# A change to a kernel

A Trainium2 kernel in raw Bass. Each change is traced through the code before it is run; then its result is given, and at the end why.

## The inputs

From the reference program:

~~~python
D_MODEL = 1024
BATCH = 1
SEQ = 128
DEPTH = 2
DEC_BATCH = 1
DEC_SEQ = 256
PAST_LEN = 128
GRID_W = 64
CHUNK = 128
Q_BLOCK = 128
SGU_GROUPS = 4
SGU_WIDTH = 256
MLA_HEADS = 4
MLA_Q_LORA = 256
MLA_KV_LORA = 128
MLA_NOPE = 64
MLA_ROPE = 32
MLA_V = 64
NA_HEADS = 4
NA_HEAD_DIM = 64
NA_WIN_ROWS = 8
NA_WIN_COLS = 16
DIFF_HEADS = 4
DIFF_QK_DIM = 64
DIFF_V_DIM = 2 * DIFF_QK_DIM
N_BRANCHES = 4
PEER_HEADS = 8
PEER_N_KEYS = 128
PEER_N_EXPERTS = PEER_N_KEYS * PEER_N_KEYS
PEER_KEY_DIM = 256
PEER_TOPK = 16
PEER_TOKEN_BLOCK = 128
ROPE_THETA = 10000.0
LN_EPS = 1e-6
NEG_BIG = -1e30
DEEPNORM_ALPHA = (2 * DEPTH) ** 0.25
DEEPNORM_BETA = (8 * DEPTH) ** -0.25
SPLITS = (SGU_WIDTH, SGU_WIDTH,
          MLA_Q_LORA, MLA_KV_LORA, MLA_ROPE,
          NA_HEADS * NA_HEAD_DIM, NA_HEADS * NA_HEAD_DIM, NA_HEADS * NA_HEAD_DIM,
          DIFF_HEADS * 2 * DIFF_QK_DIM, DIFF_HEADS * 2 * DIFF_QK_DIM, DIFF_HEADS * DIFF_V_DIM)
IN_WIDTH = sum(SPLITS)
~~~

The reference program's inputs, by name, type and shape:

~~~text
x_prompt: float32 [1, 128, 1024]
x_sample: float32 [1, 256, 1024]
cache_mla_ckv: float32 [1, 2, 128, 128]
cache_mla_krope: float32 [1, 2, 128, 32]
cache_na_k: float32 [1, 2, 128, 4, 64]
cache_na_v: float32 [1, 2, 128, 4, 64]
cache_diff_k: float32 [1, 2, 128, 4, 128]
cache_diff_v: float32 [1, 2, 128, 4, 128]
c: float32 [1, 1024]
c_ctx: float32 [1024]
w_mod: float32 [2, 1024, 6144]
b_mod: float32 [2, 6144]
w_in: float32 [2, 1024, 3232]
sgu_norm_g: float32 [2, 256]
sgu_w: float32 [2, 4, 128, 128]
sgu_b: float32 [2, 4, 128]
mla_q_norm_g: float32 [2, 256]
mla_w_uq: float32 [2, 256, 384]
mla_kv_norm_g: float32 [2, 128]
mla_w_ukv: float32 [2, 128, 512]
na_rpb: float32 [2, 4, 15, 31]
diff_lambda_q1: float32 [2, 64]
diff_lambda_k1: float32 [2, 64]
diff_lambda_q2: float32 [2, 64]
diff_lambda_k2: float32 [2, 64]
diff_norm_g: float32 [2, 128]
w_branch_a: float32 [2, 256, 1024]
w_branch_b: float32 [2, 256, 1024]
w_branch_c: float32 [2, 256, 1024]
w_branch_d: float32 [2, 512, 1024]
w_gate: float32 [2, 1024, 4096]
b_gate: float32 [2, 4096]
w_out: float32 [2, 1024, 1024]
ln1_g: float32 [2, 1024]
ln1_b: float32 [2, 1024]
peer_w_q: float32 [2, 1024, 2048]
peer_subkeys: float32 [2, 8, 2, 128, 128]
peer_u: float32 [2, 16384, 1024]
peer_v: float32 [2, 16384, 1024]
ln2_g: float32 [2, 1024]
ln2_b: float32 [2, 1024]
~~~

## The kernel

This version passes the check below. Parts that the changes do not touch are left out, as marked.

~~~python
from contextlib import ExitStack
import math
import numpy as np
import concourse.bass as bass
from concourse import mybir
F32 = mybir.dt.float32
I32 = mybir.dt.int32
U32 = mybir.dt.uint32
ALU = mybir.AluOpType
ACT = mybir.ActivationFunctionType
AX = mybir.AxisListType
P = 128
D = 1024
KD = D // P
DEPTH = 2
NT = 3
NTOK = NT * P
GRID_W = 64
EPS = 1e-6
ALPHA = (2 * DEPTH) ** 0.25
HEADS = 4
NOPE, ROPE, MV = 64, 32, 64
MQK = NOPE + ROPE
NA_D = 64
DQK, DV = 64, 128
PH, TOPK, NKEYS = 8, 16, 128
NEXP = NKEYS * NKEYS
# ... lines 28 to 30 left out
NEG_BIG = -1e30
LOWEST = -3.0e38
IN_W = 3232
AU, AV, CQ, CKV, KR, NQ, NK, NV, DQ, DK, DVO = 0, 256, 512, 768, 896, 928, 1184, 1440, 1696, 2208, 2720
C_CKV, C_KR, C_NK, C_NV, C_DK, C_DV, C_W = 0, 128, 160, 416, 672, 1184, 1696
OUT_A, OUT_B, OUT_C, OUT_D, OUT_W = 0, 256, 512, 768, 1280
R_SG, R_KVG, R_DG, R_LAM, R_L1G, R_L1B, R_L2G, R_L2B, R_W = 0, 256, 384, 512, 768, 1792, 2816, 3840, 4864
C_BM, C_BG, C_SB, C_QG, C_LI, C_EO, C_LO, COLS = 0, 48, 80, 84, 86, 88, 89, 90
K_ID, K_ON, K_MA, K_IO, K_C16, K_S16, K_C32, K_S32, K_W = 0, 128, 256, 512, 528, 560, 592, 656, 720
W_SLOT = 4 * 512
W_RING = 4
TT_FIRST = [0, 3, 7, 11]
B_NQ, B_NK, B_DQ, B_DK, TT_BLOCKS = 3, 5, 7, 11, 15
TT_SRC = [[CQ, CQ + 128, CKV], [NQ, NQ + 128, NK, NK + 128],
          [DQ + 128 * i for i in range(4)], [DK + 128 * i for i in range(4)]]
TT_CACHE = {0: [(2, C_CKV)], 1: [(2, C_NK), (3, C_NK + 128)], 3: [(i, C_DK + 128 * i) for i in range(4)]}
HEAD_LIST = [(t, kind, h) for kind in "BCD" for t in range(NT) for h in range(HEADS)]
# ... lines 48 to 50 left out
P_BUFS = 6
# ... lines 52 to 54 left out
def spread(ap, axis, n):
    shape = list(ap.shape)
    shape[axis] = n
    return ap.broadcast_to(shape)
# ... lines 59 to 64 left out
def branch_items(b):
    ot = [("ot", b, k) for k in range(BRANCH_K[b])]
    out = []
    for half in range(2):
        gates = [("gate", b, 4 * half + n) for n in range(4)]
        products = [("br", b, 4 * half + n) for n in range(4)]
        if half == 0:
            out += {0: ot, 3: gates + ot}.get(b, ot + gates) + products
        else:
            out += gates + products
    if b == 3:
        out[len(out) // 2:len(out) // 2] = [("gb", i, q) for i in (0, 1) for q in range(2)]
    return out
def middle_order():
    per = len(HEAD_LIST) // 3
    mods = [[4, 5], [6, 7, 8], [9, 10, 11]]
    last = 0
    for w in range(len(HEAD_LIST) + HEAD_LAG + 1):
        p = min(w // per, 2)
        i = w - p * per
        scores, rest = head_step(w)
        if i == 0:
# ... lines 87 to 96 stand in the diff
        yield from share[i]
        yield from rest
MOD_FIRST = [("mod", 0)] + [x for j in range(1, 4) for x in (("mod", j), ("modt", j - 1))] + [("modt", 3)]
def plan_items():
    out = [(x, "v") for x in MOD_FIRST]
    out += [(("hT", t, q), "av"[q]) for t in range(NT) for q in range(2)]
    out += [(("proj", j, t), "a" if j == 0 or (j + t) % 2 else "v") for j in range(7) for t in range(NT)]
    out += [(x, "a") for x in GATES_FIRST]
    out += [(("sgu", t), "v") for t in range(NT)]
    out += [(("tt", t, g), "v" if g == 0 else "a") for t in range(4) for g in range(4) if t < NT or g in TT_CACHE]
    out += [(("mq", t), "v") for t in range(NT)]
    out += [(("kv", b), "a") for b in range(4)]
# ... lines 109 to 114 stand in the diff
        else:
            out.append((it, "v" if it[0] in ("o", "br", "mod", "modt") else "a"))
    out += [(("mix", j, t), "v") for j in range(2) for t in range(NT)]
    out += [(("h2T", t, q), "av"[q]) for t in range(NT) for q in range(2)]
# ... lines 119 to 123 left out
ITEMS = plan_items()
INDEX = {name: n for n, (name, _) in enumerate(ITEMS)}
EVAC_BY = [who for _, who in ITEMS]
EVAC_COUNT = [sum(w == who for w in EVAC_BY[:n + 1]) for n, who in enumerate(EVAC_BY)]
TOPK_PIECES = 15
BEST_PIECE = 11
# ... lines 130 to 138 stand in the diff
        SLOTS += [("small",)]
    elif _name[0] == "gate" and _name[2] % 4 == 0:
        SLOTS += [("gate", _name[1], _name[2] // 4, k) for k in range(2)]
    elif _name[0] == "br" and _name[2] % 4 == 0:
        SLOTS += [("branch", _name[1], _name[2] // 4)]
SLOTS += [("out", j, k) for j in range(2) for k in range(2)]
# ... lines 145 to 151 stand in the diff
def build(nc, a, outs):
    with ExitStack() as ctx:
        def sb(name, words, dt=F32):
            return ctx.enter_context(nc.sbuf_tensor(name, [P, words], dt))
        def sem(name):
            s = ctx.enter_context(nc.semaphore(name))
            return s
        x = sb("x", NT * D)[:, :].rearrange("p (t d) -> p t d", t=NT)
        hT = sb("hT", KD * NTOK)[:, :].rearrange("p (k n) -> p k n", k=KD)
        rows = sb("rows", R_L1G)
# ... lines 162 to 168 stand in the diff
        stat = sb("stat", 256)
        psum = ctx.enter_context(nc.psum_tensor("psum", [P, 8, 512], F32))
        ident = consts[:, K_ID:K_ID + P]
        ones = consts[:, K_ON:K_ON + P]
        WORK = 31744
        work = sb("work", WORK)
# ... lines 175 to 177 left out
        proj = region(0, NT * IN_W).rearrange("p (t n) -> p t n", t=NT)
# ... lines 179 to 189 left out
        cache = region(o, C_W)
# ... lines 191 to 193 left out
        PB = region(o, P_BUFS * 384).rearrange("p (r n) -> p r n", r=P_BUFS)
# ... lines 195 to 205 left out
        S = [region(at, 2048).rearrange("p (c n) -> p c n", c=16) for at in (0, WORK - 4096, WORK - 2048)]
# ... lines 207 to 224 left out
        i16 = sb("i16", 256, U32)[:, :].rearrange("p (c k) -> p c k", c=16)
        bi = sb("bi", 256, U32)[:, :].rearrange("p (r n) -> p r n", r=2)
        gates = sb("gates", NT * KSEL)
        experts = sb("experts", NT * KSEL + 8, I32)
        exslot = sb("exslot", 8, I32)
        dots = sb("dots", 8)
# ... lines 231 to 237 stand in the diff
        sems = {n: sem(n) for n in names}
        w_ready = [sem(f"w_ready{i}") for i in range(W_RING)]
        gotU = [sem(f"gotU{i}") for i in range(8)]
        gotV = [sem(f"gotV{i}") for i in range(8)]
# ... lines 242 to 244 left out
        loaded, psum_full, dve_evac, act_evac = (sems[n] for n in names[:4])
        def bank(name):
            return psum[:, INDEX[name] % 8, :]
        def full(eng, name):
            eng.wait_ge(psum_full, INDEX[name] + 1)
        def evacuated(eng, name):
            n = INDEX[name]
            if EVAC_BY[n] == "p":
                eng.wait_ge(sems["probs_ready"], ROW_OF[name[1:]] + 1)
            else:
                eng.wait_ge(dve_evac if EVAC_BY[n] == "v" else act_evac, EVAC_COUNT[n])
# ... lines 256 to 260 left out
        with nc.Block() as block:
            @block.sync
            def _(sp):
                for t in range(NT):
                    src = a["x_prompt"][0] if t == 0 else a["x_sample"][0, (t - 1) * P:t * P, :]
                    sp.dma_start(x[:, t, :], src).then_inc(setup_loaded, 16)
                sp.dma_start(consts[:, :], a["consts"]).then_inc(setup_loaded, 16)
                sp.dma_start(silu, a["cond"]).then_inc(setup_loaded, 16)
                sp.wait_ge(setup_loaded, 80)
            @block.scalar
            def _(act):
                act.wait_ge(setup_loaded, 80)
                nc.scalar.activation(silu, silu, ACT.Silu).then_inc(setup_done, 1)
            @block.tensor
            def _(pe):
                pe.wait_ge(setup_done, 2)
            @block.vector
            def _(dve):
# ... lines 279 to 281 left out
            def _(pool):
                pool.wait_ge(setup_done, 2)
        nc.all_engine_barrier()
        with nc.Fori(0, DEPTH) as l:
            with nc.Block() as block:
# ... lines 287 to 297 stand in the diff
                    for n, s in enumerate(SLOTS):
                        if n >= W_RING:
                            full(sp, last_item(SLOTS[n - W_RING]))
                        base = (n % W_RING) * W_SLOT
                        ready = w_ready[n % W_RING]
                        kind = s[0]
                        if kind == "small":
                            sp.dma_start(wring[:, base:base + S_W],
                                         a["small"][lay].rearrange("a p n -> p (a n)")).then_inc(ready, 16)
                        elif kind == "sub":
                            sp.dma_start(wring[:, base:base + W_SLOT],
                                         a["subT"][lay].rearrange("a p n -> p (a n)")).then_inc(ready, 16)
                        elif kind == "branch":
                            dst = wring[:, base:base + W_SLOT].rearrange("p (k n) -> p k n", k=4)[:, 0:BRANCH_K[s[1]], :]
                            sp.dma_start(dst, cols_of("w_branch_" + "abcd"[s[1]], 512 * s[2], 512, 0, BRANCH_K[s[1]])).then_inc(ready, 16)
                        else:
# ... lines 314 to 317 left out
                            sp.dma_start(dst, cols_of(name, col, width, 4 * s[-1], 4)).then_inc(ready, 16)
                    sp.wait_ge(sems["ln1_done"], 1)
                    sp.dma_start(lnrows, a["rows"][lay, R_L2G:R_W].broadcast_to([P, 2 * D])).then_inc(loaded, 16)
                    for t in range(NT):
                        sp.wait_ge(sems["x_ready"], t + 1)
                        dst = outs[0][0] if t == 0 else outs[1][0, (t - 1) * P:t * P, :]
                        sp.dma_start(dst, x[:, t, :]).then_inc(sems["stored"], 16)
                    sp.wait_ge(sems["stored"], 16 * (NT + 6))
                @block.tensor
                def _(pe):
                    def slot(s, k):
                        n = SLOT_OF[s]
                        pe.wait_ge(w_ready[n % W_RING], 16 * (n // W_RING + 1))
                        base = (n % W_RING) * W_SLOT
                        return wring[:, base:base + W_SLOT].rearrange("p (k n) -> p k n", k=k)
                    def room(name):
                        if INDEX[name] >= 8:
                            evacuated(pe, ITEMS[INDEX[name] - 8][0])
                        return bank(name)
                    def mod_item(it):
                        j = it[1]
                        out = room(it)
                        if it[0] == "mod":
                            w = [slot(("mod", j, k), 4) for k in range(2)]
                            for k in range(KD):
# ... lines 343 to 353 stand in the diff
                        out = room(("gb", i, q))
                        pe.wait_ge(sems["diag_ready"], 2 * i + q + 1)
                        nc.tensor.matmul(out, ones, diag[:, :], start=True, stop=True).then_inc(psum_full, 1)
                    def transposed(kind, src, ready, count):
                        for t in range(NT):
                            pe.wait_ge(ready, count + t)
                            for q in range(2):
                                out = room((kind, t, q))
                                for k in range(4):
                                    last = nc.tensor.transpose(out[:, k * P:(k + 1) * P],
                                                               src[:, t, (4 * q + k) * P:(4 * q + k + 1) * P], ident)
                                last.then_inc(psum_full, 1)
                    transposed("hT", xn, sems["xn_ready"], 1)
# ... lines 367 to 409 left out
                    small = slot(("small",), 1)[:, 0, :]
                    pe.wait_ge(sems["norms_ready"], 1)
# ... lines 412 to 435 left out
                    for b in range(4):
                        nc.tensor.matmul(room(("kv", b)), TT[:, 2, b * P:(b + 1) * P], small[:, S_UKV:S_UKV + 512],
                                         start=True, stop=True).then_inc(psum_full, 1)
                    for t in range(NT):
                        out = room(("mqt", t))
                        evacuated(pe, ("mq", t))
                        for h in range(HEADS):
                            last = nc.tensor.transpose(out[0:MQK, h * P:(h + 1) * P], MQ[:, t, h * MQK:(h + 1) * MQK], ident)
                        last.then_inc(psum_full, 1)
                    for b in range(4):
                        out = room(("mkt", b))
                        evacuated(pe, ("kv", b))
                        pe.wait_ge(sems["kb_ready"], 1)
                        for h in range(HEADS):
                            last = nc.tensor.transpose(out[0:MQK, h * P:(h + 1) * P], KB[:, b, h, :], ident)
                        last.then_inc(psum_full, 1)
# ... lines 452 to 458 stand in the diff
                            branch_item(it)
                            continue
                        w = it[1]
# ... lines 462 to 466 left out
                        if it[0] == "s":
                            if kind == "B":
                                q, k = MQT[0:MQK, h, t * P:(t + 1) * P], MKT[0:MQK, h, k0:k0 + nk]
                            elif kind == "C":
                                lo = 64 * (h % 2)
                                q, k = TT[lo:lo + 64, B_NQ + h // 2, t * P:(t + 1) * P], TT[lo:lo + 64, B_NK + h // 2, k0:k0 + nk]
                            else:
                                lo = 64 * it[2]
# ... lines 475 to 511 left out
                    transposed("h2T", xn2, sems["xn_ready"], NT + 1)
# ... lines 513 to 541 left out
                                                        start=True, stop=True)
                            last.then_inc(psum_full, 1)
                @block.scalar
                def _(act):
# ... lines 546 to 552 stand in the diff
                    def shift_scale(kind, t, q, sh, sc):
                        full(act, (kind, t, q))
                        evacuated(act, ("modt", 3 if kind == "hT" else 11))
                        for k in range(4):
                            n = 4 * q + k
                            last = nc.scalar.activation(hT[:, n, t * P:(t + 1) * P], bank((kind, t, q))[:, k * P:(k + 1) * P],
                                                        ACT.Identity, bias=modT[:, sh + n, cond[t]:cond[t] + 1],
                                                        scale=modT[:, sc + n, cond[t]:cond[t] + 1])
                        taken(last)
                    sq = [0]
                    def square_roots(width, scale):
                        sq[0] += 1
                        act.wait_ge(sems["sqin"], sq[0])
                        nc.scalar.activation(stat[:, 16:16 + width], stat[:, 0:width], ACT.Sqrt,
                                             bias=cols[:, C_EO:C_EO + 1], scale=scale).then_inc(sems["sqout"], 1)
                    square_roots(NT, 1.0)
                    for t in range(NT):
                        shift_scale("hT", t, 0, 0, 8)
                    for j in range(7):
                        width = min(512, IN_W - 512 * j)
                        for t in range(NT):
                            name = ("proj", j, t)
                            if EVAC_BY[INDEX[name]] != "a":
                                continue
                            full(act, name)
                            taken(nc.scalar.activation(proj[:, t, 512 * j:512 * j + width], bank(name)[:, 0:width],
                                                       ACT.Gelu if j == 0 else ACT.Copy))
                    square_roots(3 * NT, 1.0)
                    def branch_item(it):
# ... lines 582 to 585 left out
                        full(act, it)
                        if it[0] == "ot":
                            if n == 0 and b >= 2:
                                full(act, ("o", 12 * b - 1))
                            taken(nc.scalar.copy(outT[b][:, n, :], bank(it)[:, 0:NTOK]))
                        elif it[0] == "gate":
                            i = 8 * b + n
                            if 4 <= i < 12:
                                evacuated(act, ("br", 0, i - 4))
                            elif i >= 12:
                                act.wait_ge(sems["merge_done"], i - 11)
                            else:
                                act.wait_ge(sems["bias_ready"], 1)
                            nc.scalar.activation(sg[:, n % 4, :], bank(it)[:, 0:NTOK], ACT.Exp, scale=-1.0,
                                                 bias=cols[:, C_BG + i:C_BG + i + 1]).then_inc(sems["sigmoid_exp"], 1)
                            act.wait_ge(sems["sigmoid_exp"], i + 1)
                            taken(nc.scalar.add(sg[:, n % 4, :], sg[:, n % 4, :], 1.0))
                    for it in GATES_FIRST:
                        branch_item(it)
# ... lines 605 to 611 stand in the diff
                    for t in range(4):
                        for g in range(1, 4):
                            if t == NT and g not in TT_CACHE:
                                continue
                            name = ("tt", t, g)
                            full(act, name)
                            lo = 2 if (t == NT and g == 1) else 0
                            b0 = TT_FIRST[g]
                            taken(nc.scalar.copy(TT[:, b0 + lo:b0 + 4, t * P:(t + 1) * P],
                                                 bank(name)[:, lo * P:512].rearrange("p (b n) -> p b n", n=P)))
                    for b in range(4):
                        full(act, ("kv", b))
                        src = bank(("kv", b)).rearrange("p (h n) -> p h n", h=HEADS)
                        nc.scalar.copy(KB[:, b, :, 0:NOPE], src[:, :, 0:NOPE])
                        taken(nc.scalar.copy(VB[:, b, :].rearrange("p (h n) -> p h n", h=HEADS), src[:, :, NOPE:NOPE + MV]))
                    for b in range(4):
                        full(act, ("mkt", b))
# ... lines 629 to 635 stand in the diff
                            continue
                        w = it[1]
                        t, kind, h = HEAD_LIST[w]
                        nk = P * len(key_blocks(t))
                        if it[0] == "s":
                            r = ROW_OF[(w, it[2])]
                            if r >= P_BUFS:
                                full(act, ("pt", ROWS[r - P_BUFS][0]))
                            act.wait_ge(sems["negmax_ready"], r + 1)
                            if kind == "C" and t:
                                c = sum(1 for q_ in HEAD_LIST[:w] if q_[1] == "C" and q_[0])
                                src, scale = nbs[:, c % 2, 0:nk], 1.0
                            else:
                                src, scale = bank(it)[:, 0:nk], (MQK if kind == "B" else 64) ** -0.5
                            ins = nc.scalar.activation(PB[:, r % P_BUFS, 0:nk], src, ACT.Exp, bias=stat[:, 64 + r:65 + r],
                                                       scale=scale, accum_out=stat[:, 112 + r:113 + r])
                            ins.then_inc(sems["probs_ready"], 1)
# ... lines 653 to 659 left out
                    act.dma_start(lnrows, a["rows"][lay, R_L1G:R_L2G].broadcast_to([P, 2 * D])).then_inc(loaded, 16)
# ... lines 661 to 705 left out
                def _(dve):
                    cond = [0, 1, 1]
                    steps = [0]
                    dve_step = sems["dve_step"]
                    def step(ins):
                        steps[0] += 1
                        ins.then_inc(dve_step, 1)
                    def sync():
                        dve.wait_ge(dve_step, steps[0])
# ... lines 715 to 717 left out
                    def taken(ins):
                        return ins.then_inc(dve_evac, 1)
                    sq = [0]
                    def roots(width):
                        sync()
                        sq[0] += 1
                        dve.sem_inc(sems["sqin"], 1)
                        dve.wait_ge(sems["sqout"], sq[0])
# ... lines 726 to 732 left out
                        sync()
                        link(nc.vector.bn_aggr(bn[:, 36 + 2 * slot_:38 + 2 * slot_], part))
                        step(nc.vector.tensor_copy(stat[:, slot_:slot_ + 1], bn[:, 37 + 2 * slot_:38 + 2 * slot_]))
                    def normalised(dst, ts, ready):
# ... lines 737 to 761 stand in the diff
                                if (i, q) == (0, 0):
                                    evacuated(dve, ("modt", 11))
                                else:
                                    full(dve, ("gb", (2 * i + q - 1) // 2, (2 * i + q - 1) % 2))
                                base = 16 if i < 2 else 40
                                for k in range(4):
# ... lines 768 to 780 stand in the diff
                        for k in range(4):
                            n = 4 + k
                            last = nc.vector.tensor_scalar(hT[:, n, t * P:(t + 1) * P], bank((kind, t, 1))[:, k * P:(k + 1) * P],
                                                           modT[:, sc + n, cond[t]:cond[t] + 1],
                                                           modT[:, sh + n, cond[t]:cond[t] + 1], ALU.mult, ALU.add)
# ... lines 786 to 791 stand in the diff
                            name = ("proj", j, t)
                            if EVAC_BY[INDEX[name]] == "v":
                                full(dve, name)
                                taken(nc.vector.tensor_copy(proj[:, t, 512 * j:512 * j + width], bank(name)[:, 0:width]))
                    all_evacuated(dve, [("proj", j, t) for j in range(7) for t in range(NT)])
                    for t in range(NT):
                        mean_var(t, proj[:, t, AV:AV + 256], 256)
                        for i, (c, width) in enumerate([(CQ, 256), (CKV, 128)]):
                            n = 3 + 3 * i + t
                            mean_var(n, proj[:, t, c:c + width], width)
                            sync()
                            link(nc.vector.scalar_tensor_tensor(out=stat[:, n:n + 1], in0=bn[:, 36 + 2 * n:37 + 2 * n],
                                                                scalar=bn[:, 36 + 2 * n:37 + 2 * n],
                                                                in1=bn[:, 37 + 2 * n:38 + 2 * n], op0=ALU.mult, op1=ALU.add))
# ... lines 806 to 819 left out
                    dve.sem_inc(sems["new_ready"], 1)
# ... lines 821 to 839 left out
                    dve.sem_inc(sems["norms_ready"], 1)
# ... lines 841 to 848 left out
                    dve.sem_inc(sems["lam_in"], 1)
# ... lines 850 to 874 left out
                    dve.sem_inc(sems["kb_ready"], 1)
                    hold = nbs.rearrange("p r n -> p (r n)")
                    for t in range(NT):
# ... lines 878 to 882 left out
                        else:
                            sync()
                            step(nc.vector.tensor_copy(dst[:, :, 0:NOPE], src[:, :, 0:NOPE]))
                            taken(rotate(dst[:, :, NOPE:MQK], src[:, :, NOPE:MQK], t, HEADS, 16, K_C16, K_S16))
                            evacuated(dve, ("mq", t))
                    for t in range(NT):
                        full(dve, ("mqt", t))
                        taken(nc.vector.tensor_copy(MQT[0:MQK, :, t * P:(t + 1) * P],
                                                    bank(("mqt", t))[0:MQK, :].rearrange("p (h n) -> p h n", h=HEADS)))
                    negmax = sems["negmax_ready"]
                    def branch_item(it):
                        b, n = it[1:]
                        evacuated(dve, ("gate", b, n))
                        link(nc.vector.reciprocal(sg[:, n % 4, :], sg[:, n % 4, :]))
                        full(dve, it)
                        dst = mergedT[:, n, :] if b == 0 else sg[:, n % 4, :]
                        taken(nc.vector.tensor_tensor(dst, bank(it)[:, 0:NTOK], sg[:, n % 4, :], ALU.mult))
                        if b:
                            evacuated(dve, it)
# ... lines 902 to 908 stand in the diff
                            branch_item(it)
                            continue
                        if it[0] in ("ot", "gate"):
                            continue
# ... lines 913 to 915 left out
                        if it[0] == "s":
                            r = ROW_OF[(w, it[2])]
                            full(dve, it)
                            nm = stat[:, 64 + r:65 + r]
                            if kind == "C" and t:
# ... lines 921 to 923 left out
                                step(nc.vector.scalar_tensor_tensor(out=nbs[:, c % 2, 0:256], in0=bank(it)[:, 0:256], scalar=NA_D ** -0.5,
# ... lines 925 to 928 left out
                            else:
                                link(nc.vector.tensor_reduce(nm, bank(it)[:, 0:nk], AX.X, ALU.max, negate=True))
                                nc.vector.tensor_scalar(nm, nm, (MQK if kind == "B" else 64) ** -0.5, None, ALU.mult).then_inc(negmax, 1)
                        elif it[0] == "pt":
# ... lines 933 to 937 left out
                            if kind == "D":
# ... lines 939 to 941 left out
                                nc.vector.scalar_tensor_tensor(out=p1, in0=p1, scalar=stat[:, 112 + r:113 + r], in1=p2,
                                                               op0=ALU.mult, op1=ALU.add).then_inc(sems["weights_ready"], 1)
# ... lines 944 to 968 left out
                    dve.sem_inc(sems["outs_ready"], 1)
# ... lines 970 to 974 left out
                    dve.sem_inc(sems["merged_ready"], 1)
# ... lines 976 to 991 left out
                    def affine(ts, ready):
# ... lines 993 to 995 left out
                        for t in ts:
                            ins = nc.vector.tensor_tensor(x[:, t, :], x[:, t, :], lnrows[:, D:2 * D], ALU.add)
                            if ready is None:
                                step(ins)
                            else:
                                ins.then_inc(ready, 1)
# ... lines 1002 to 1009 left out
                    dve.wait_ge(loaded, 80)
                    for t in range(NT):
# ... lines 1012 to 1016 left out
                        normalised(xn2, [t], sems["xn_ready"])
                        if t:
                            shift_scale("h2T", t - 1, 24, 32)
                    dve.sem_inc(sems["ln1_done"], 1)
# ... lines 1021 to 1114 left out
                    dve.sem_inc(acc_done, 10)
                    def expert_step(t, i):
                        for g in range(2):
                            for j in range(GROUP * g, GROUP * (g + 1)):
                                dve.wait_ge(gotU[j], l * per_layer + i * 16 + 16 * (STEPS * t + 1))
                                nc.vector.tensor_tensor_reduce(ringU[:, j, :], ringU[:, j, :], h2[:, t, :], 1.0, 0.0,
                                                               ALU.mult, ALU.add, dots[:, j:j + 1]).then_inc(sems["dots_ready"], 1)
                        for g in range(2):
                            dve.wait_ge(sems["gelu_ready"], i * 2 + (2 * STEPS * t + g + 1))
                            nc.vector.tensor_tensor(wts[:, GROUP * g:GROUP * (g + 1)], acts[:, GROUP * g:GROUP * (g + 1)],
                                                    gates[:, bass.ds(i * 2 * GROUP + (t * KSEL + GROUP * g), GROUP)],
                                                    ALU.mult).then_inc(acc_done, 1)
# ... lines 1127 to 1131 left out
                            for j in range(GROUP * g, GROUP * (g + 1)):
                                dve.wait_ge(acc_done, i * 10 + (10 * STEPS * t + 10 + 5 * g + 1 + j - GROUP * g))
                                nc.vector.scalar_tensor_tensor(out=y[:, 0, :], in0=ringV[:, j, :], scalar=wts[:, j:j + 1],
                                                               in1=y[:, 0, :], op0=ALU.mult, op1=ALU.add).then_inc(acc_done, 1)
                    for t in range(NT):
# ... lines 1137 to 1153 left out
                        dve.wait_ge(loaded, 96)
# ... lines 1155 to 1157 left out
                def _(pool):
                    for t in range(NT):
                        with pool.Fori(0, STEPS) as i:
                            for g in range(2):
                                for ring, table, got in ((ringU, "peer_u", gotU), (ringV, "peer_v", gotV)):
# ... lines 1163 to 1166 left out
                                    pool.sem_inc(gather_gate, 1)
                                    for j in range(GROUP * g, GROUP * (g + 1)):
                                        pool.indirect_dma_start(ring[:, j, :], None, a[table],
                                                                bass.IndirectOffsetOnAxis(ap=exslot[:, j:j + 1], axis=0))\
                                            .then_inc(got[j], 16)
            nc.all_engine_barrier()
            for s in list(sems.values()) + w_ready:
# ... lines 1174 to 1178 left out
def shape_constants():
    c = np.zeros((P, K_W), np.float32)
    c[:, K_ID:K_ID + P] = np.eye(P)
    c[:, K_ON:K_ON + P] = 1
    col = np.arange(GRID_W)
    start = np.clip(col - 8, 0, GRID_W - 16)
    inside = (col[None] >= start[:, None]) & (col[None] < start[:, None] + 16)
    c[:, K_MA:K_MA + 256] = np.tile(np.where(inside, 0.0, NEG_BIG), (2, 4))
    c[:, K_IO:K_IO + 16] = np.arange(16)
    tok = np.arange(256)
    for half, kc, ks in ((16, K_C16, K_S16), (32, K_C32, K_S32)):
        nf = half // 2
        inv = (np.float32(10000.0) ** (-np.arange(nf, dtype=np.float32) / nf)).astype(np.float32)
        row, cc = (tok // GRID_W).astype(np.float32), (tok % GRID_W).astype(np.float32)
        ang = np.concatenate([row[:, None] * inv, cc[:, None] * inv], 1).astype(np.float32)
        for t in range(2):
            c[:, kc + t * half:kc + (t + 1) * half] = np.cos(ang[t * P:(t + 1) * P])
            c[:, ks + t * half:ks + (t + 1) * half] = np.sin(ang[t * P:(t + 1) * P])
    return c
def layouts(v):
    cat = np.concatenate
    lam = cat([v[n] for n in ("diff_lambda_q1", "diff_lambda_k1", "diff_lambda_q2", "diff_lambda_k2")], 1)
    rows = cat([v["sgu_norm_g"], v["mla_kv_norm_g"], v["diff_norm_g"], lam, v["ln1_g"], v["ln1_b"], v["ln2_g"], v["ln2_b"]], 1)
    colT = lambda w, n: w.reshape(DEPTH, n, P).transpose(0, 2, 1)
    init = [0.8 - 0.6 * math.exp(-0.3 * l) for l in range(DEPTH)]
    fixed = np.zeros((DEPTH, P, 4), np.float32)
    for l in range(DEPTH):
        fixed[l] = [init[l], 1 - init[l], EPS, l * NEXP]
    cols = cat([colT(v["b_mod"], 48), colT(v["b_gate"], 32), v["sgu_b"].transpose(0, 2, 1), colT(v["mla_q_norm_g"], 2), fixed], 2)
    flat = lambda w: w[0].reshape(DEPTH, P, -1)
    cache = cat([flat(v[n]) for n in ("cache_mla_ckv", "cache_mla_krope", "cache_na_k", "cache_na_v", "cache_diff_k", "cache_diff_v")], 2)
    q = np.arange(2 * P)
    r, c = q // GRID_W, q % GRID_W
    dr = r[None, :] - r[:, None] + 7
    dc = np.clip(c[None, :] - c[:, None], -15, 15) + 15
    rpb = v["na_rpb"][:, :, dr, dc].reshape(DEPTH, HEADS, 2, P, 256).transpose(0, 3, 2, 1, 4).reshape(DEPTH, P, -1)
    uq = v["mla_w_uq"].reshape(DEPTH, 2, P, 384).transpose(0, 2, 1, 3).reshape(DEPTH, P, 768)
    sgw = v["sgu_w"].transpose(0, 3, 1, 2).reshape(DEPTH, P, 512)
    small = cat([uq, v["mla_w_ukv"], sgw], 2)
    subT = v["peer_subkeys"].reshape(DEPTH, 16, P, P).transpose(0, 3, 1, 2).reshape(DEPTH, P, 2048)
    cond = np.stack([v["c_ctx"].reshape(KD, P).T, v["c"][0].reshape(KD, P).T], 2)
    out = dict(rows=rows, cols=cols, cache=cache, rpb=rpb, small=small, subT=subT, cond=cond, consts=shape_constants())
    for n in ("x_prompt", "x_sample", "w_mod", "w_in", "w_gate", "w_out", "peer_w_q", "w_branch_a", "w_branch_b", "w_branch_c", "w_branch_d"):
        out[n] = v[n]
    for n in ("peer_u", "peer_v"):
        out[n] = v[n].reshape(DEPTH * NEXP, D)
    return {n: np.ascontiguousarray(w) for n, w in out.items()}
# ... lines 1226 to 1235 left out
~~~

## The check

Each version is built for the chip and then run in the instruction-level simulator with its race detector on. The run must end, and the outputs must be finite and agree with the reference within bounds. A version can fail by a data race, a semaphore race, a deadlock, NaN or inf, wrong values, a read of memory that it has not written, or a refusal by the build. The simulator fills memory that was never written with NaN and refuses most reads of bytes that still belong to an earlier tile.

## Change 1, to the kernel above

~~~diff
--- before.py
+++ after.py
@@ -87,10 +87,10 @@
             wait = HEAD_LAG + 1 if p else 0
             steps = per if p < 2 else per + HEAD_LAG + 1
             late = branch_items(p)
-            pending = [x for j in mods[p] for x in (("mod", j), ("modt", j))]
             share = [[] for _ in range(steps)]
+            pending = [x for j in mods[p] for x in (("macc", j, 0), ("macc", j, 1), ("modt", j))]
             for n, x in enumerate(pending):
-                share[min((n + 1) // 2 if p else n, steps - 1)].append(x)
+                share[n].append(x)
             for n, x in enumerate(late):
                 share[wait + n * (steps - wait) // len(late)].append(x)
         yield from scores
@@ -109,6 +109,8 @@
     out += [(("mqt", t), "v") for t in range(NT)]
     out += [(("mkt", b), "a") for b in range(4)]
     for it in list(middle_order()) + branch_items(3):
+        if it[0] == "macc":
+            continue
         if it[0] == "s":
             t, kind, h = HEAD_LIST[it[1]]
             out.append((it, "v" if kind == "C" and t else "p"))
@@ -130,9 +132,11 @@
 STEP_PIECES = [[(1 + n // TOPK_PIECES, n % TOPK_PIECES) for n in range(2 * TOPK_PIECES)
                 if n * STEPS // (2 * TOPK_PIECES) == i] for i in range(STEPS)]
 SLOTS = []
-for _name, _ in ITEMS:
+for _name in ([x for x, _ in ITEMS[:INDEX[("mkt", 3)] + 1]] + list(middle_order()) + branch_items(3)):
     if _name[0] == "mod":
         SLOTS += [("mod", _name[1], k) for k in range(2)]
+    elif _name[0] == "macc":
+        SLOTS += [("mod", _name[1], _name[2])]
     elif _name[0] == "proj" and _name[2] == 0:
         SLOTS += [("in", _name[1], k) for k in range(2)]
     elif _name == ("sgu", 0):
@@ -145,7 +149,7 @@
 SLOTS += [("pq", j, k) for j in range(4) for k in range(2)] + [("sub",)]
 SLOT_OF = {s: n for n, s in enumerate(SLOTS)}
 def last_item(s):
-    return {"mod": lambda: ("mod", s[1]), "in": lambda: ("proj", s[1], NT - 1), "small": lambda: ("kv", 3),
+    return {"mod": lambda: ("mod" if s[1] < 4 else "modt", s[1]), "in": lambda: ("proj", s[1], NT - 1), "small": lambda: ("kv", 3),
             "gate": lambda: ("gate", s[1], 4 * s[2] + 3), "branch": lambda: ("br", s[1], 4 * s[2] + 3),
             "out": lambda: ("mix", s[1], NT - 1), "pq": lambda: ("pq", 4 * s[1] + 3), "sub": lambda: ("ps", NT - 1, 3)}[s[0]]()
 S_UQ, S_UKV, S_SW, S_W = 0, 768, 1280, 1792
@@ -162,7 +166,8 @@
         bias = sb("bias", 2 * HEADS * 256)[:, :].rearrange("p (t h n) -> p t h n", t=2, h=HEADS)
         cols = sb("cols", COLS)
         consts = sb("consts", K_W)
-        diag = sb("diag", 512)
+        modacc = sb("modacc", 1024)[:, :].rearrange("p (c n) -> p c n", c=2)
+        modrow = diag = modacc[:, 0, :]
         modT = sb("modT", 96)[:, :].rearrange("p (n c) -> p n c", c=2)
         silu = sb("silu", 16)[:, :].rearrange("p (k c) -> p k c", c=2)
         wring = sb("wring", W_RING * W_SLOT)
@@ -231,7 +236,7 @@
         acts = sb("acts", 8)
         wts = sb("wts", 8)
         names = ["loaded", "psum_full", "dve_evac", "act_evac", "dve_step", "ln1_done", "merge_done",
-                 "diag_ready", "bias_ready", "sigmoid_exp", "xn_ready", "norms_ready", "kb_ready",
+                 "diag_ready", "bias_ready", "macc_ready", "sigmoid_exp", "xn_ready", "norms_ready", "kb_ready",
                  "negmax_ready", "probs_ready", "nbs_ready", "weights_ready", "outs_ready", "merged_ready",
                  "h2_ready", "best_ready", "gate_exp", "experts_ready", "dots_ready", "gelu_ready", "stored",
                  "new_ready", "x_ready", "sqin", "sqout", "lam_in", "lam_out", "acc_done"]
@@ -287,11 +292,6 @@
                 @block.sync
                 def _(sp):
                     lay = bass.ds(l, 1)
-                    sp.dma_start(cols[:, :], a["cols"][lay].rearrange("a p n -> p (a n)")).then_inc(loaded, 16)
-                    sp.dma_start(rows[:, :], a["rows"][lay, 0:R_L1G].broadcast_to([P, R_L1G])).then_inc(loaded, 16)
-                    sp.dma_start(cache, a["cache"][lay].rearrange("a p n -> p (a n)")).then_inc(loaded, 16)
-                    sp.dma_start(bias.rearrange("p t h n -> p (t h n)"),
-                                 a["rpb"][lay].rearrange("a p n -> p (a n)")).then_inc(loaded, 16)
                     def cols_of(name, j, width, k0, nk):
                         w = a[name][lay].rearrange("a (k p) n -> p (a k) n", p=P)
                         return w[:, k0:k0 + nk, j:j + width]
@@ -343,11 +343,18 @@
                                 last = nc.tensor.matmul(out[0:2, :], silu[:, k, :], w[k // 4][:, k % 4, :],
                                                         start=(k == 0), stop=(k == KD - 1))
                         else:
-                            evacuated(pe, ("mod", j))
+                            if j < 4:
+                                evacuated(pe, ("mod", j))
+                            else:
+                                pe.wait_ge(sems["macc_ready"], j - 3)
                             for n in range(4):
-                                last = nc.tensor.transpose(out[:, 2 * n:2 * n + 2], diag[0:2, n * P:(n + 1) * P], ident[0:2, 0:2])
+                                if j < 4:
+                                    last = nc.tensor.transpose(out[:, 2 * n:2 * n + 2], modrow[0:2, n * P:(n + 1) * P], ident[0:2, 0:2])
+                                else:
+                                    for c in range(2):
+                                        last = nc.tensor.matmul(out[:, 2 * n + c:2 * n + c + 1], modacc[:, c, n * P:(n + 1) * P],
+                                                                ones[:, 0:1], start=True, stop=True)
                         last.then_inc(psum_full, 1)
-                    pe.wait_ge(loaded, 64)
                     for it in MOD_FIRST:
                         mod_item(it)
                     def spread_gains(i, q):
@@ -452,7 +459,9 @@
                     all_evacuated(pe, [("mqt", 2), ("mkt", 3)])
                     all_evacuated(pe, [("tt", t, g) for t in range(4) for g in range(4) if t < NT or g in TT_CACHE])
                     for it in middle_order():
-                        if it[0] in ("mod", "modt"):
+                        if it[0] == "macc":
+                            continue
+                        if it[0] == "modt":
                             mod_item(it)
                             continue
                         if it[0] in ("ot", "gate", "br"):
@@ -546,7 +555,12 @@
                     cond = [0, 1, 1]
                     def taken(ins):
                         return ins.then_inc(act_evac, 1)
-                    act.wait_ge(loaded, 64)
+                    lay = bass.ds(l, 1)
+                    act.dma_start(cols[:, :], a["cols"][lay].rearrange("a p n -> p (a n)")).then_inc(loaded, 16)
+                    act.dma_start(rows[:, :], a["rows"][lay, 0:R_L1G].broadcast_to([P, R_L1G])).then_inc(loaded, 16)
+                    act.dma_start(cache, a["cache"][lay].rearrange("a p n -> p (a n)")).then_inc(loaded, 16)
+                    act.dma_start(bias.rearrange("p t h n -> p (t h n)"),
+                                 a["rpb"][lay].rearrange("a p n -> p (a n)")).then_inc(loaded, 16)
                     def take_gains(i, q):
                         full(act, ("gb", i, q))
                         taken(nc.scalar.copy(gains[:, i % 2, q * 512:(q + 1) * 512], bank(("gb", i, q))))
@@ -605,7 +619,6 @@
                     act.wait_ge(sems["lam_in"], 1)
                     nc.scalar.activation(stat[:, 48:50], stat[:, 46:48], ACT.Exp).then_inc(sems["lam_out"], 1)
                     act.wait_ge(sems["new_ready"], 1)
-                    lay = bass.ds(l, 1)
                     for i, (c, width) in enumerate([(CKV, 128), (KR, 32), (NK, 256), (NV, 256), (DK, 512), (DVO, 512)]):
                         act.dma_start(outs[2 + i][lay].rearrange("a p n -> p (a n)"), proj[:, 0, c:c + width])\
                            .then_inc(sems["stored"], 16)
@@ -629,7 +642,7 @@
                         taken(nc.scalar.copy(MKT[0:MQK, :, b * P:(b + 1) * P],
                                              bank(("mkt", b))[0:MQK, :].rearrange("p (h n) -> p h n", h=HEADS)))
                     for it in middle_order():
-                        if it[0] in ("mod", "modt", "br"):
+                        if it[0] in ("macc", "modt", "br"):
                             continue
                         if it[0] in ("ot", "gate"):
                             branch_item(it)
@@ -737,25 +750,6 @@
                         for i, t in enumerate(ts):
                             nc.vector.tensor_scalar(dst[:, t, :], x[:, t, :], bn[:, 36 + 2 * i:37 + 2 * i], stat[:, 32 + i:33 + i],
                                                     ALU.subtract, ALU.mult).then_inc(ready, 1)
-                    dve.wait_ge(loaded, 64)
-                    for lo in (8, 32):
-                        step(nc.vector.tensor_scalar(cols[:, C_BM + lo:C_BM + lo + 8], cols[:, C_BM + lo:C_BM + lo + 8], 1.0, None, ALU.add))
-                    nc.vector.tensor_scalar(cols[:, C_BG:C_BG + 32], cols[:, C_BG:C_BG + 32], -1.0, None, ALU.mult)\
-                        .then_inc(sems["bias_ready"], 1)
-                    sync()
-                    def mod_item(it):
-                        j = it[1]
-                        full(dve, it)
-                        if it[0] == "mod":
-                            if j:
-                                full(dve, ("modt", j - 1))
-                            taken(nc.vector.tensor_copy(diag[0:2, :], bank(it)[0:2, :]))
-                        else:
-                            taken(nc.vector.tensor_tensor(modT[:, 4 * j:4 * j + 4, :],
-                                                          bank(it)[:, 0:8].rearrange("p (n c) -> p n c", c=2),
-                                                          spread(cols[:, C_BM + 4 * j:C_BM + 4 * j + 4].unsqueeze(2), 2, 2), ALU.add))
-                    for it in MOD_FIRST:
-                        mod_item(it)
                     def diagonals(pair):
                         for i in pair:
                             for q in range(2):
@@ -768,13 +762,48 @@
                                     last = nc.vector.tensor_scalar(diag[:, k * P:(k + 1) * P], ident,
                                                                    modT[:, base + 4 * q + k, i % 2:i % 2 + 1], None, ALU.mult)
                                 last.then_inc(sems["diag_ready"], 1)
-                    for t in range(2):
-                        for h in range(HEADS):
-                            step(nc.vector.tensor_tensor(bias[:, t, h, :], bias[:, t, h, :], consts[:, K_MA:K_MA + 256], ALU.add))
                     for t in range(NT):
                         mean_var(t, x[:, t, :], D)
                     roots(NT)
                     normalised(xn, range(NT), sems["xn_ready"])
+                    dve.wait_ge(loaded, 64)
+                    for lo in (8, 32):
+                        step(nc.vector.tensor_scalar(cols[:, C_BM + lo:C_BM + lo + 8], cols[:, C_BM + lo:C_BM + lo + 8], 1.0, None, ALU.add))
+                    nc.vector.tensor_scalar(cols[:, C_BG:C_BG + 32], cols[:, C_BG:C_BG + 32], -1.0, None, ALU.mult)\
+                        .then_inc(sems["bias_ready"], 1)
+                    sync()
+                    def mod_products(j, half):
+                        if half == 0:
+                            full(dve, ("modt", j - 1))
+                        n = SLOT_OF[("mod", j, half)]
+                        dve.wait_ge(w_ready[n % W_RING], 16 * (n // W_RING + 1))
+                        w = wring[:, n % W_RING * W_SLOT:(n % W_RING + 1) * W_SLOT].rearrange("p (k n) -> p k n", k=4)
+                        for k in range(4):
+                            for c in range(2):
+                                s_ = silu[:, 4 * half + k, c:c + 1]
+                                if half == 0 and k == 0:
+                                    ins = nc.vector.tensor_scalar(modacc[:, c, :], w[:, k, :], s_, None, ALU.mult)
+                                else:
+                                    dve.wait_ge(dve_step, steps[0] - 1)
+                                    ins = nc.vector.scalar_tensor_tensor(out=modacc[:, c, :], in0=w[:, k, :], scalar=s_,
+                                                                         in1=modacc[:, c, :], op0=ALU.mult, op1=ALU.add)
+                                step(ins)
+                        if half == 1:
+                            sync()
+                            dve.sem_inc(sems["macc_ready"], 1)
+                    def mod_item(it):
+                        j = it[1]
+                        full(dve, it)
+                        if it[0] == "mod":
+                            if j:
+                                full(dve, ("modt", j - 1))
+                            taken(nc.vector.tensor_copy(modrow[0:2, :], bank(it)[0:2, :]))
+                        else:
+                            taken(nc.vector.tensor_tensor(modT[:, 4 * j:4 * j + 4, :],
+                                                          bank(it)[:, 0:8].rearrange("p (n c) -> p n c", c=2),
+                                                          spread(cols[:, C_BM + 4 * j:C_BM + 4 * j + 4].unsqueeze(2), 2, 2), ALU.add))
+                    for it in MOD_FIRST:
+                        mod_item(it)
                     def shift_scale(kind, t, sh, sc):
                         full(dve, (kind, t, 1))
                         evacuated(dve, ("modt", 3 if kind == "hT" else 11))
@@ -786,6 +815,9 @@
                         taken(last)
                     for t in range(NT):
                         shift_scale("hT", t, 0, 8)
+                    for t in range(2):
+                        for h in range(HEADS):
+                            step(nc.vector.tensor_tensor(bias[:, t, h, :], bias[:, t, h, :], consts[:, K_MA:K_MA + 256], ALU.add))
                     for j in range(7):
                         width = min(512, IN_W - 512 * j)
                         for t in range(NT):
@@ -902,7 +934,10 @@
                             nc.vector.tensor_tensor(mergedT[:, n, :], mergedT[:, n, :], sg[:, n % 4, :], ALU.add)\
                                 .then_inc(sems["merge_done"], 1)
                     for it in middle_order():
-                        if it[0] in ("mod", "modt"):
+                        if it[0] == "macc":
+                            mod_products(it[1], it[2])
+                            continue
+                        if it[0] == "modt":
                             mod_item(it)
                             continue
                         if it[0] == "br":
~~~

### Trace

1. Hunks in order.
 - `middle_order`: pending becomes `macc j 0`, `macc j 1`, `modt j`, one per step.
 - `plan_items`: `macc` gets no ITEMS entry, so no PSUM bank.
 - SLOTS: built from items through `("mkt", 3)`, then the middle with `macc` (one slot per half), then `branch_items(3)`.
 - `last_item`: mod slots with j >= 4 are freed by `("modt", j)`.
 - Buffers: `modacc` [P,2,512] replaces `diag`; `modrow` and `diag` alias its first half.
 - Semaphore `macc_ready` is added.
 - SP: loads of `cols`, `rows`, `cache`, `bias` leave.
 - PE: modt for j >= 4 waits `macc_ready` and sums by matmul with `ones`; `pe.wait_ge(loaded, 64)` goes.
 - ACT: gains the four loads and loses `act.wait_ge(loaded, 64)`; `lay` moves up.
 - DVE: statistics, `roots(NT)` and `normalised` move ahead of `dve.wait_ge(loaded, 64)`; `mod_products` is new; mask adds move after the hT shifts.

2. Is the arithmetic equal? `modacc[p,c,n]` sums `w[p,k,n]*silu[p,k,c]` over 8 k. The matmul with `ones[:, 0:1]` sums over p into column `2*n+c`, which is the layout modt reads. Eight start flags clear written bits in one bank, but not data, and each column has a single matmul, so nothing is lost. Operands are SBUF fp32 from partition 0, and the output is PSUM. This closes.

3. Does the step table fit? per = 36//3 = 12; pending has 6, 9, 9 entries, so the largest n is 8 and `share[n]` exists. `macc` is skipped by PE and ACT, and DVE handles it. PE takes modt there, and ACT skips it.

4. Can the weight ring deadlock? Before the middle stand mod 0-7, in 8-21, gate 22-23 and small 24, taking GATES_FIRST (left out) as the gates that `branch_items(0)` omits. Then 25 = mod(4,0), 26 = mod(4,1), 27 = branch(0,0), 28-29 = mod 5, 30-31 = gate(0,1), 32 = branch(0,1). Slot 29 needs slot 25's last item, modt 4 at step 2; it is used at step 4. Slot 30 needs modt 4, and slot 31 needs br(0,3) at step 4, used at step 5. Slot 32 needs modt 5.
 For p = 1, with HEAD_LAG left out and tried as 2: mod 6 = 33-34, mod 7 = 35-36, gate = 37-38 at step 4, mod(8,0) = 39, branch = 40, mod(8,1) = 41, gate = 42-43 at step 8. Slot 41 needs gate(1,3), step 5; slot 43 needs modt 8, first in step 8. With lag 4 the same holds.
 For p = 2, lag 2: mod(11,0) = 51 at step 6 needs modt 10 at step 5; gate slot 55 at step 9 needs modt 11 at step 8. No cycle appears.

5. Are the ring and accumulator accesses ordered? DVE waits `w_ready[...]` at `16 * (n // W_RING + 1)`. After half 1, `sync()` precedes the `macc_ready` increment; PE waits `j - 3`, and SP reloads only after modt j is full. The next increment of that slot's semaphore therefore follows DVE's wait. Half 0 waits `full(dve, ("modt", j - 1))`, so PE has read `modacc`, including the `modrow` alias at j = 4.

6. Is `steps[0] - 1` enough? With S steps before k = 0, c = 0 becomes S+1 and c = 1 becomes S+2. At k = 1, c = 0 waits S+1, its own predecessor; c = 1 then waits S+2. At half 1 the first wait covers c = 0 of half 0 and the second covers c = 1; other steps in between only raise the number. VectorE's queue is strict FIFO. The first k = 0 writes have no hazard because of step 5. This closes.

7. Diag alias: the first diagonals wait `evacuated(dve, ("modt", 11))`, after PE's last read of `modacc`. Space grows by 512 words, 2048 bytes a partition; the total cannot be formed because lines among the allocations are left out.

8. Who waits for the moved loads? All four are now issued on ACT with `.then_inc(loaded, 16)`. Removed waits: PE's (its modt reads `modrow`, not `cols`), and ACT's. The remaining wait for 64 is DVE's. The gate read of `cols[:, C_BG + i...]` waits `bias_ready`, raised after it. The hT shifts wait modt 3, evacuated after it.

9. Is every ACT read of `cols` behind such a chain? ACT's first compute call is `square_roots(NT, 1.0)`: it waits `sems["sqin"]` for 1, then runs Sqrt with `bias=cols[:, C_EO:C_EO + 1]`, column 88, the EPS value. `cols` is written by the first of the four DMAs just issued on ACT. Nothing waits `loaded` between them; the lines from `cond` through `square_roots` are all printed.

10. Does `sqin` carry the order? DVE raises it in `roots`: `sync()`, then `dve.sem_inc(sems["sqin"], 1)`. The call is now the second thing after the helper definitions: `mean_var(t, x[:, t, :], D)` for three tiles, then `roots(NT)`, `normalised`, and only then `dve.wait_ge(loaded, 64)`. The statistics read `x`, ordered by the setup wait and barrier, and have no tie to `cols`. A few helper lines are left out, but the printed start of `roots` goes from `sync()` to the increment with no wait on `loaded`. Before the change both engines waited 64 first.

11. Does issuing the DMA from ACT order it before ACT's own activation? The Trainium skill's DMA page says data has landed only once the full completion increment has arrived; issuing merely hands descriptors to the 16 engines. So the DMA write of `cols` and the Sqrt's read of column 88 are unordered. This holds in layer 0 and layer 1: the barrier at the loop's end precedes the new DMA and does not order its completion.

12. What shows first? Three 1024-wide statistics passes take about a microsecond each on VectorE at 0.96 GHz, against roughly 2 µs fixed cost for a DMA, so the EPS bytes may well be present in time. NaN is then unlikely, but the missing order remains on every schedule, and the race detector is on.

13. Remaining place: `xn` is now written before the `loaded` wait while the `cache` DMA may be in flight. Whether the regions overlap is in lines left out. The moved mask adds still follow the wait on 64, and their results precede the middle's bias reads.

14. Weighing: the ring, the accumulation and the PE reduction close. The unordered pair is the ACT-issued DMA into `cols` against the first Sqrt's bias read. It is met near the start of layer 0 and does not depend on timing. The expected failure is a data race.

Verdict before the run: it fails with a data race (chance of passing: 4 in 100).

### Result

The version failed with a data race.

~~~text
RaceCondition: Single-core race (core 0)
READ(cols) without proper synchronization with prior op WRITE(cols) that updates loaded to 16, but this READ only waited on loaded >= 0. The prior op is SDMA packets on HWDGE queue of Activation (qActDynamicHW) engines 0,1,2,3,4,5,6,7,8,9,10,11,12,13,14,15 (#0 on engine 0).
Prior Instruction I-2457 : ACT DMACopy out=[dt.float32@cols_set:[[90, 128], [1, 90]], R64[Activation_bcreg0_lo:Activation_bcreg0_hi]] in=[dt.float32@in_cols_set:R[Activation_tmp_2455][[90, 128], [1, 90]], R64[Activation_bcreg0_lo:Activation_bcreg0_hi]] queue=qActDynamicHW mode=Copy oob_is_err=True cce_op=AluOpType.bypass single_packet=False ant_dge_precooked=True  update:S[loaded]+=16
Current Instruction I-2474 : ACT Activation wait:S[sqin]>=1 out=[dt.float32@stat_set+16:[[256, 128], [1, 3]]] in=[dt.float32@stat_set:[[256, 128], [1, 3]], dt.float32@cols_set+88:[[90, 128], [1, 1]], 1, 0] func=ActivationFunctionType.Sqrt  update:S[sqout]++1
~~~

## Trying a fix

Steps 9 to 11 found this fault: I-2457 is ACT's DMA into `cols`, and I-2474 is the first Sqrt, reading column 88 behind `sqin` >= 1 only. A repair must make ACT wait for all four loads, since one semaphore counts them.

~~~diff
--- before.py
+++ after.py
@@ -580,4 +580,5 @@
                         nc.scalar.activation(stat[:, 16:16 + width], stat[:, 0:width], ACT.Sqrt,
                                              bias=cols[:, C_EO:C_EO + 1], scale=scale).then_inc(sems["sqout"], 1)
+                    act.wait_ge(loaded, 64)
                     square_roots(NT, 1.0)
                     for t in range(NT):
~~~

The wait at 64 stands after all four DMAs are issued and before the first read of `cols`, so EPS has landed. DVE may still compute its statistics first, and the DMAs wait on neither engine, so no cycle arises. The later fifth increment on ACT follows this wait. The remaining risk is a fault hidden until now in the `macc` slots, the `modacc` reduction or the early `xn` writes; the trace found none in the first two, and `xn` likely stands apart from `cache`. Chance of passing: 85 in 100.

The patched version passed the check.

The pass confirms the cure in the simulator; the patched version was not run on a chip. It adds more order than needed: of the four loaded buffers Sqrt reads only `cols`, yet it waits for `rows`, `cache` and `bias` too. "must make ACT wait for all four loads" is false: a semaphore of its own for `cols` would do. "early `xn` writes" are no remaining risk: `roots(NT)` waits `sqout`, so `normalised` follows the loads, and that overlap is given up.

## Why change 1 failed

The rule comes from the Trainium skill's page on DMA: data has landed only when the full completion increment has arrived; issuing on the same engine does not order a DMA's write before that engine's later read. In the starting kernel ACT's own `act.wait_ge(loaded, 64)` protected the read, and so did DVE's wait ahead of `roots(NT)`.

A chip has the same gap: in layer 0 a late DMA would give Sqrt an arbitrary bias. In layer 1 the column already holds the same EPS.

The trace in hindsight. Steps 8 to 11 decided it, and they hold. Recounted: 12 steps in the first third, slots 25 to 55, the `steps[0] - 1` waits and the 2048 bytes hold. Step 4 rests on the left-out `GATES_FIRST` and a guessed lag of 2; its "With lag 4 the same holds" came without working. The patched version keeps the ring order and `mod_products`, and the simulator objects to neither. Step 13's possible race between the `xn` writes and the `cache` DMA cannot arise in the patched version, because there the `xn` writes follow the loads. In the starting kernel too `xn` is written after `cache` has landed, and PE transposes from `cache` only after it has read `xn`. An overlap of the two would have put wrong values there, so the passing checks speak against one, though the regions are in left-out lines. Step 12's remark on timing was not measured.

To carry over. When loads move to another queue and a wait on their semaphore is dropped or moved later, list every read and write of those buffers on each engine, bias and scale operands included, and find for each a semaphore path from the full completion count.
